# A change to a kernel

A Trainium2 kernel in Tile. Each change is traced through the code before it is run; then its result is given, and at the end why.

## The inputs

From the reference program:

~~~python
D_MODEL = 1024
BATCH = 1
SEQ = 512
DEPTH = 2
DEC_BATCH = 8
DEC_SEQ = 8
PAST_LEN = 4096
PAGE_SIZE = 128
N_MIXERS = 4
ALPHA = (2 * DEPTH) ** 0.25
BETA = (8 * DEPTH) ** -0.25
LN_EPS = 1e-5
RMS_EPS = 1e-5
S5_WIDTH = D_MODEL
S5_GROUP = 16
S5_GROUPS = S5_WIDTH // S5_GROUP
S5_STATE = 64
POOL_WIDTH = D_MODEL
POOL_WINDOWS = (2, 4, 8, 16)
POOL_GROUP = POOL_WIDTH // len(POOL_WINDOWS)
POOL_BUF = max(POOL_WINDOWS) - 1
CMLP_WIDTH = D_MODEL
CMLP_CHUNK = 128
CMLP_HEADS = 4
CMLP_HEAD_DIM = CMLP_WIDTH // CMLP_HEADS
SSD_INNER = 2 * D_MODEL
SSD_HEAD_DIM = 64
SSD_HEADS = SSD_INNER // SSD_HEAD_DIM
SSD_STATE = 128
SSD_GROUPS = 4
SSD_CONV = 4
SSD_CHUNK = 128
SSD_CONV_DIM = SSD_INNER + 2 * SSD_GROUPS * SSD_STATE
SSD_PROJ = SSD_INNER + SSD_CONV_DIM + SSD_HEADS
PEER_HEADS = 8
PEER_NKEYS = 128
PEER_EXPERTS = PEER_NKEYS * PEER_NKEYS
PEER_TOPK = 16
PEER_QDIM = 256
PEER_HALF = PEER_QDIM // 2
PEER_BLOCK = 128
kernel_name = 'hybrid_s5_pool_gmlp_ssd_peer_step'
~~~

The reference program's inputs, by name, type and shape:

~~~text
x_prompt: float32 [1, 512, 1024]
x_sample: float32 [8, 8, 1024]
state_s5_re: float32 [8, 64, 64]
state_s5_im: float32 [8, 64, 64]
state_pool: float32 [8, 15, 1024]
state_ssd_conv: float32 [8, 3, 3072]
state_ssd: float32 [8, 32, 64, 128]
s5_w_in: float32 [1024, 1024]
s5_a_re: float32 [64, 64]
s5_a_im: float32 [64, 64]
s5_log_dt: float32 [64]
s5_b_re: float32 [64, 64, 16]
s5_b_im: float32 [64, 64, 16]
s5_c_re: float32 [64, 16, 64]
s5_c_im: float32 [64, 16, 64]
s5_d: float32 [1024]
s5_w_glu: float32 [1024, 1024]
s5_b_glu: float32 [1024]
s5_w_out: float32 [1024, 1024]
pool_w_in: float32 [1024, 1024]
pool_w_grp: float32 [4, 256, 256]
pool_scale: float32 [1024]
pool_w_out: float32 [1024, 1024]
cmlp_w_in: float32 [1024, 2048]
cmlp_b_in: float32 [2048]
cmlp_ln_g: float32 [1024]
cmlp_ln_b: float32 [1024]
cmlp_w_s: float32 [4, 128, 128]
cmlp_b_s: float32 [4, 128]
cmlp_w_out: float32 [1024, 1024]
ssd_w_in: float32 [1024, 5152]
ssd_conv_w: float32 [4, 3072]
ssd_conv_b: float32 [3072]
ssd_dt_bias: float32 [32]
ssd_a_log: float32 [32]
ssd_d: float32 [32]
ssd_norm_g: float32 [2048]
ssd_w_out: float32 [2048, 1024]
ln1_g: float32 [2, 1024]
ln1_b: float32 [2, 1024]
ln2_g: float32 [2, 1024]
ln2_b: float32 [2, 1024]
peer_w_q: float32 [2, 1024, 2048]
peer_keys: float32 [2, 8, 2, 128, 128]
peer_u: float32 [2, 16384, 1024]
peer_v: float32 [2, 16384, 1024]
~~~

## The kernel

This version passes the check below. Parts that the changes do not touch are left out, as marked.

~~~python
from contextlib import ExitStack
import numpy as np
import concourse.bass as bass
import concourse.tile as tile
from concourse import mybir
F32 = mybir.dt.float32
F32R = mybir.dt.float32r
F16 = mybir.dt.float16
I32 = mybir.dt.int32
U32 = mybir.dt.uint32
AF = mybir.ActivationFunctionType
OP = mybir.AluOpType
# ... lines 13 to 15 left out
D = 1024
KD = 8
SEQ = 512
NB = 8
TS = 64
NT = SEQ + TS
NC = 72
ND = 384
NX = 640
ALPHA = float(4.0 ** 0.25)
EPS = 1e-5
MAGIC = 12582912.0
GS = 16384.0
STEP = -1.0
# ... lines 30 to 36 stand in the diff
OFF = [0, 16, 24, 29, 33, 36, 38, 40] + list(range(42, 50))
class Weights:
    def __init__(self, k, pool, srcs):
        self.k, self.pool, self.srcs = k, pool, srcs
        self.raw, self.hl = {}, {}
        self.nl = self.nh = self.ns = self.nu = 0
    def load(self, n):
        while self.nl < min(n, len(self.srcs)):
# ... lines 45 to 49 left out
    def high(self, n):
        while self.nh < min(n, len(self.srcs)):
            self.load(self.nh + 1)
            nk = self.srcs[self.nh][1]
            h = self.pool.tile([128, KD, 128], F32R, name="wh", bufs=2)
            self.k.nc.scalar.activation(h[:, :nk], self.raw[self.nh], AF.Copy)
            self.hl[self.nh] = [h]
            self.nh += 1
    def split(self, n):
        self.high(n)
        while self.ns < min(n, len(self.srcs)):
            nk = self.srcs[self.ns][1]
            h, l = self.hl[self.ns][0], self.pool.tile([128, KD, 128], F32R, name="wl", bufs=2)
            e = self.k.nc.gpsimd if self.srcs[self.ns][2:] else self.k.nc.vector
            e.tensor_tensor(l[:, :nk], self.raw.pop(self.ns), h[:, :nk].bitcast(F32), op=OP.subtract)
            self.hl[self.ns].append(l)
            self.ns += 1
    def next(self, ahead=1):
        self.split(self.nu + 1)
        self.load(self.nu + 3)
        w = self.hl.pop(self.nu)
        self.nu += 1
        return w
    def next_raw(self):
        if self.nh > self.nu:
            return None
        self.load(self.nu + 3)
        w = self.raw.pop(self.nu)
        self.nu += 1
        self.nh = self.ns = self.nu
# ... lines 80 to 85 left out
class K:
    def __init__(self, tc, I, O, dbg=None):
        self.tc, self.nc, self.I, self.O, self.dbg = tc, tc.nc, I, O, dbg or {}
        self.st, self.pre = {}, []
    def mm(self, out, lhsT, rhs, start, stop):
        self.nc.tensor.matmul(out, lhsT, rhs, start=start, stop=stop)
    def split(self, h, l, src):
        self.nc.scalar.activation(h, src, AF.Copy)
        self.nc.vector.tensor_tensor(l, src, h.bitcast(F32), op=OP.subtract)
    def pool(self, st, name, **kw):
        kw = dict(bufs=1, side="right", reuse_waits="tile") | kw
        return st.enter_context(self.tc.tile_pool(name=name, **kw))
    def ps(self):
        return self.psa.tile([128, 512], F32, name="pa")
    def psB(self):
        return self.psb.tile([128, 512], F32, name="pb")
    def run(self):
        with ExitStack() as ctx:
# ... lines 104 to 113 left out
            for layer in range(2):
                if layer:
                    srcs += [(I["pw_in"][m], KD) for m in range(KD)] + [(I["w_grp"][m], 2) for m in range(KD)]
                srcs += [(I["w_q"][layer, c], KD, "pool") for c in range(16)] + [(I["U"][layer, a], KD) for a in ORDER]
# ... lines 118 to 120 left out
            for layer in range(2):
                self.s5() if layer == 0 else self.pool_mixer()
                self.peer(layer)
    def consts(self):
        nc, c = self.nc, self.const
        V, G = nc.vector, nc.gpsimd
        it = c.tile([128, 128], I32, name="it")
        G.iota(it, pattern=[[1, 128]], base=0, channel_multiplier=-1)
        self.ident = c.tile([128, 128], F32, name="ident")
        V.tensor_scalar(self.ident, it, 0.0, None, op0=OP.is_equal)
        self.fold = c.tile([128, 128], F32, name="fold")
        V.tensor_scalar(it, it, 63, None, op0=OP.bitwise_and)
        V.tensor_scalar(self.fold, it, 0.0, None, op0=OP.is_equal)
# ... lines 134 to 136 left out
    def route_consts(self, c):
        nc = self.nc
        V, G = nc.vector, nc.gpsimd
        it2 = c.tile([128, 16], I32, name="it2")
        G.iota(it2, pattern=[[1, 16]], base=0, channel_multiplier=0)
        self.off = c.tile([128, 2, 16], F16, name="off")
        for r in range(16):
            G.memset(self.off[:, 0, r:r + 1], float(OFF[r]))
            G.memset(self.off[:, 1, r:r + 1], float(OFF[r] - (OFF[r - 1] if r else 0)))
        self.iota16 = c.tile([128, 16], F16, name="iota16")
        V.tensor_copy(self.iota16, it2)
    def passthrough(self):
# ... lines 149 to 161 left out
        for b in range(NB):
            Q.dma_start(O["ssd_s"][b].rearrange("h p n -> (h p) n"), I["state_ssd"][b].rearrange("h p n -> (h p) n"))
            yield
    def proj(self, outs, w, xh, xl, nk=KD, k0=0, ks=None):
        h, l = w
        for k in ks or range(nk):
            for i, (a, b) in enumerate(((h, xh), (h, xl), (l, xh))):
                for o, sl in outs:
                    self.mm(o, a[:, k, :], b[:, k0 + k, sl], k == 0 and i == 0, k == nk - 1 and i == 2)
    def exp_(self, out, x, p, tag):
        V = self.nc.vector
        n = x.shape[1]
        m, r, q = (p.tile([128, n], F32, name=f"{tag}{i}") for i in range(3))
        ti = p.tile([128, n], I32, name=f"{tag}i")
        yield V.tensor_scalar(r, x, 88.0, -87.0, op0=OP.min, op1=OP.max)
        yield V.tensor_scalar(m, r, 1.4426950408889634, MAGIC, op0=OP.mult, op1=OP.add)
        yield V.tensor_scalar(m, m, MAGIC, None, op0=OP.subtract)
        yield V.scalar_tensor_tensor(r, m, -0.693359375, r, op0=OP.mult, op1=OP.add)
        V.tensor_scalar(ti, m, 127.0, None, op0=OP.add)
        yield V.scalar_tensor_tensor(r, m, 2.12194440e-4, r, op0=OP.mult, op1=OP.add)
        V.tensor_scalar(ti, ti, 23, None, op0=OP.logical_shift_left)
        yield V.tensor_scalar(q, r, 1.0 / 40320, None, op0=OP.mult)
        for f in (5040.0, 720.0, 120.0, 24.0, 6.0, 2.0, 1.0):
            yield V.scalar_tensor_tensor(q, q, 1.0 / f, r, op0=OP.add, op1=OP.mult)
        yield V.scalar_tensor_tensor(out, q, 1.0, ti.bitcast(F32), op0=OP.add, op1=OP.mult)
    def sincos(self, sn, cs, ang, p):
        V = self.nc.vector
        n = ang.shape[1]
        m, r, z, s, c = (p.tile([128, n], F32, name=f"sc{i}") for i in range(5))
        yield V.tensor_scalar(m, ang, 0.15915494309189535, MAGIC, op0=OP.mult, op1=OP.add)
        yield V.tensor_scalar(m, m, MAGIC, None, op0=OP.subtract)
# ... lines 193 to 195 left out
        yield V.tensor_scalar(r, r, 0.5, None, op0=OP.mult)
        yield V.tensor_tensor(z, r, r, op=OP.mult)
# ... lines 198 to 205 left out
        V.scalar_tensor_tensor(s, s, 1.0, r, op0=OP.add, op1=OP.mult)
        yield V.scalar_tensor_tensor(c, c, -0.5, z, op0=OP.add, op1=OP.mult)
        V.scalar_tensor_tensor(cs, s, -2.0, s, op0=OP.mult, op1=OP.mult)
        yield V.tensor_scalar(c, c, 1.0, None, op0=OP.add)
        V.tensor_scalar(cs, cs, 1.0, None, op0=OP.add)
        yield V.scalar_tensor_tensor(sn, s, 2.0, c, op0=OP.mult, op1=OP.mult)
    def s5(self):
        tc, nc, I, O = self.tc, self.nc, self.I, self.O
        V, G, A, S = nc.vector, nc.gpsimd, nc.scalar, nc.sync
# ... lines 215 to 217 left out
        p2 = self.pool(R2, "s5c")
# ... lines 219 to 245 left out
        def powered(E, jobs, a, b, last):
            def args(e, w):
                n, k = e.stop - e.start, len(range(9)[w])
                sh = [128, n, k, 16]
# ... lines 250 to 258 left out
        def params():
            dt, mag, ang, sn, cs, lad = (small(k) for k in ("dt", "mag", "ang", "sn", "cs", "lad"))
            den, t1, t2 = (small(k) for k in ("den", "t1", "t2"))
# ... lines 262 to 285 left out
            for b in (1, 2, 4):
                sh = [128, b, 64]
# ... lines 288 to 300 left out
            fr, fi, lm = sn, cs, mag
# ... lines 302 to 373 left out
        for _ in par:
            pass
        R2.close()
        p2 = self.pool(R2, "s5d")
# ... lines 378 to 420 left out
        for h in range(2):
            rows, e = slice(64 * h, 64 * h + 64), slice(32 * h, 32 * h + 32)
# ... lines 423 to 425 left out
        for b in (1, 2, 4):
            sh = [128, b, 32]
# ... lines 428 to 439 left out
        def steps(jobs):
            ws = []
# ... lines 442 to 480 left out
        for q in range(4):
# ... lines 482 to 486 left out
            for g4 in range(0, 16, 4):
                o = self.ps()
                for a in range(4):
                    for h in range(2):
                        rows = slice(64 * h, 64 * h + 64)
# ... lines 492 to 495 left out
        for g0 in range(0, 64, 8):
# ... lines 497 to 507 left out
            if g0 % 16 == 8:
                gs = slice(g0 - 8, g0 + 8)
# ... lines 510 to 515 left out
        for st in (R4, R3, R2, R1, R0):
            st.close()
        per = self.per = self.ctx.enter_context(tc.tile_pool(name="per", bufs=1, side="right", reuse_waits="tile"))
# ... lines 519 to 523 left out
        p5 = L1.enter_context(tc.tile_pool(name="s5f", bufs=1, reuse_waits="tile"))
        gH = p5.tile([128, KD, NT], F32R, name="gH"); gL = p5.tile([128, KD, NT], F32R, name="gL")
# ... lines 526 to 535 left out
        def states():
            hf = HF.rearrange("p a r g -> p (a r) g")
            for a0, n in ((0, 2), (2, 4), (6, 4), (10, 4), (14, 4)):
# ... lines 539 to 543 left out
                for a in range(n):
                    nm = "s5_re" if a % 2 == 0 else "s5_im"
# ... lines 546 to 548 left out
        def gate(m, o):
# ... lines 550 to 584 left out
        gate(*last)
        L1.close()
        L0.close()
        self.out_proj(0)
        R0.close()
    def out_load(self, wsrc, layer, p):
# ... lines 591 to 595 left out
        ln = self.ln_load("ln1", layer, *(p.tile([128, D], F32, name=n) for n in ("gain", "bias")))
        self.wo = part, parts, ln, {}, p
    def out_split(self, n, p):
        part, parts, ln, hl, _ = self.wo
        while len(hl) < min(n, 16):
# ... lines 601 to 605 left out
            if len(parts) < 16:
                parts.append(part(len(parts)))
    def out_proj(self, layer):
        nc, I = self.nc, self.I
        oH, oL = self.xH, self.xL
        st = ExitStack()
        p = self.pool(st, f"wo{layer}")
        part, parts, ln, hl, _ = self.wo
        def res(tt):
            for half in range(2):
                o = self.ps()
                for k in range(KD):
                    self.out_split(8 * half + k + 3, p)
                    h, l = hl[8 * half + k]
                    a, b = oH[:, k, 128 * tt:128 * tt + 128], oL[:, k, 128 * tt:128 * tt + 128]
                    self.mm(o, a, h, k == 0, False)
                    self.mm(o, a, l, False, False)
                    self.mm(o, b, h, False, k == KD - 1)
                xs = self.x[:, tt, 512 * half:512 * half + 512]
                yield nc.vector.scalar_tensor_tensor(xs, xs, ALPHA, o, op0=OP.mult, op1=OP.add)
                yield self.stats(tt, half, p)
        self.norms(res, ln, p, lambda tt: None, True, False)
        if f"x1_{layer}" in self.dbg:
            nc.sync.dma_start(self.dbg[f"x1_{layer}"], self.x)
        st.close()
    def ln_load(self, name, layer, gain, bias):
        nc, I = self.nc, self.I
        nc.sync.dma_start(gain, I[name + "_g"][layer:layer + 1, :].to_broadcast([128, D]))
        nc.sync.dma_start(bias, I[name + "_b"][layer:layer + 1, :].to_broadcast([128, D]))
        return gain, bias
    def stats(self, tt, half, p):
        if half == 0:
            self.st[tt] = p.tile([128, 2, 6], F32, name=f"st{tt}")
        self.nc.vector.bn_stats(self.st[tt][:, half, :], self.x[:, tt, 512 * half:512 * half + 512])
    def layer_norm(self, tt, ln, p):
        V = self.nc.vector
        x = self.x[:, tt, :]
        v = p.tile([128, 5], F32, name="rs", bufs=2)
        ve, y, t, mv = v[:, 0:1], v[:, 1:2], v[:, 2:3], v[:, 3:5]
        yield V.bn_aggr(mv, self.st.pop(tt))
        yield V.tensor_scalar(ve, mv[:, 1:2], EPS, -0.5, op0=OP.add, op1=OP.mult)
        yi = y.bitcast(I32)
        yield V.scalar_tensor_tensor(x, x, mv[:, 0:1], ln[0], op0=OP.subtract, op1=OP.mult)
        yield V.tensor_scalar(yi, ve.bitcast(I32), 1, None, op0=OP.arith_shift_right)
        yield V.tensor_scalar(yi, yi, -1, 0x1ef759df, op0=OP.mult, op1=OP.add)
        for _ in range(3):
            yield V.scalar_tensor_tensor(t, y, ve, y, op0=OP.mult, op1=OP.mult)
            yield V.scalar_tensor_tensor(y, t, 1.5, y, op0=OP.add, op1=OP.mult)
        yield V.scalar_tensor_tensor(x, x, y, ln[1], op0=OP.mult, op1=OP.add)
    def early(self):
        w, o = self.W.next(), self.ps()
        self.proj([(o[:, :ND], slice(0, ND))], w, self.xH, self.xL)
        self.pre.append((w, o))
        if len(self.pre) == 1:
            self.W.ahead()
    def projected(self, n):
        if self.pre:
            w, o = self.pre.pop(0)
            outs = [(self.ps()[:, :NT - ND], slice(ND, NT))]
            self.proj(outs, w, self.xH, self.xL)
            outs.insert(0, (o[:, :ND], slice(0, ND)))
        else:
            outs = [(self.ps()[:, :b - a], slice(a, b)) for a, b in ((0, n), (n, NT))]
            self.proj(outs, self.W.next(), self.xH, self.xL)
        return outs
    def norms(self, res, ln, p, then, transposed, beside):
        run = {}
        def rest(tt):
            yield from self.layer_norm(tt, ln, p)
            then(tt)
            if transposed:
                yield from self.transpose_x(tt)
        for _ in res(0):
            pass
        for tt in range(5):
            a, b = rest(tt), res(tt + 1) if tt < 4 else iter(())
            c = run.pop(tt - 1, iter(()))
            for i, _ in enumerate(a):
                if beside:
                    next(b, None)
                if i in (0, 5, 7):
                    next(c, None)
                if i == 11:
                    break
            for _ in b:
                pass
            for _ in c:
                pass
            if transposed and tt > 2:
                self.early()
            run[tt] = a
        for _ in run[4]:
            pass
    def transpose_x(self, tt):
        cols = slice(128 * tt, 128 * tt + 128)
        q = []
        for k0 in (0, 4):
            q.append(self.psB())
            for k in range(4):
                self.nc.tensor.transpose(q[-1][:, 128 * k:128 * k + 128], self.x[:, tt, 128 * (k0 + k):128 * (k0 + k) + 128], self.ident)
            self.nc.scalar.activation(self.xH[:, k0:k0 + 4, cols], q[-1].rearrange("p (k t) -> p k t", k=4), AF.Copy)
        yield
        for k0, o in zip((0, 4), q):
            h = self.xH[:, k0:k0 + 4, cols]
            yield self.nc.vector.tensor_tensor(self.xL[:, k0:k0 + 4, cols], o.rearrange("p (k t) -> p k t", k=4), h.bitcast(F32), op=OP.subtract)
    def pool_mixer(self):
        tc, nc, I, O = self.tc, self.nc, self.I, self.O
        V, G, A, S = nc.vector, nc.gpsimd, nc.scalar, nc.sync
        st, st2 = ExitStack(), ExitStack()
        po_ = self.pool(st, "pmo")
        oH, oL = self.xH, self.xL
        sc = po_.tile([128, KD], F32, name="sc")
        S.dma_start(sc, I["pool_scale"])
        p = self.pool(st2, "pm")
        cp = p.tile([128, KD, 16 + SEQ], F32, name="cp")
        cs = p.tile([128, KD, NB, 24], F32, name="cs")
        sp = p.tile([128, KD, NB, 15], F32, name="sp")
# ... lines 723 to 725 left out
        S.dma_start(O["pool_s"][:, 0:7, :], I["state_pool"][:, 8:15, :])
        G.memset(cp[:, :, :16], 0.0)
        G.memset(cs[:, :, :, 0:1], 0.0)
        G.tensor_copy(cs[:, :, :, 1:16], sp)
        cf = p.tile([128, 16], F32, name="cf")
        rc = p.tile([128, 4, 16], F32, name="rc")
        V.tensor_copy(cf, ci)
        for g in range(4):
# ... lines 734 to 741 stand in the diff
                cur = src
# ... lines 743 to 756 stand in the diff
                w_ = n if buf is cp else TS
                sp_ = pH[:, ms, dst0:dst0 + w_], pL[:, ms, dst0:dst0 + w_], po
                out.append(lambda sp_=sp_: self.split(*sp_))
            return out
        late = []
        for m in range(KD):
            outs = self.projected(ND)
            self.W.ahead()
            (a, _), (b, _) = outs
            A.activation(cp[:, m, 16:16 + ND], a, AF.Copy)
            A.activation(cp[:, m, 16 + ND:], b[:, :SEQ - ND], AF.Copy)
# ... lines 768 to 774 stand in the diff
                for h in range(2):
                    o = self.ps()
                    for a in range(4):
                        m = 4 * h + a
                        t = cp[:, m, SEQ:]
                        if sample:
                            t = p.tile([128, TS], F32, name="rt", bufs=2)
                            G.tensor_copy(t.rearrange("p (b t) -> p b t", b=NB), cs[:, m, :, 16:])
                        nc.tensor.transpose(o[:n, 128 * a:128 * a + 128], t, self.ident)
                    A.activation(row[:n, 512 * h:512 * h + 512], o[:n, :], AF.Copy)
                if not sample:
                    S.dma_start(O["pool_p"][0], row[1:16, :])
                else:
                    for b in range(NB):
                        S.dma_start(O["pool_s"][b, 7:15, :], row[8 * b:8 * b + 8, :])
# ... lines 790 to 796 stand in the diff
            if m == 6:
                rows()
                self.out_split(WS[1], po_)
            w = self.W.next()
            o = [self.ps(), self.ps()]
            self.proj([(o[0], slice(0, SEQ)), (o[1][:, :TS], slice(SEQ, NT))], w, pH, pL, nk=2, k0=2 * (m // 2))
            self.W.ahead()
            s_ = sc[:, m:m + 1]
            A.activation(oH[:, m, :SEQ], o[0], AF.Copy, scale=s_)
            V.scalar_tensor_tensor(oL[:, m, :SEQ], o[0], s_, oH[:, m, :SEQ].bitcast(F32), op0=OP.mult, op1=OP.subtract)
            o2 = o[1][:, None, :TS].to_broadcast([128, 2, TS])
            h2, l2 = (t[:, m, SEQ:].rearrange("p (r t) -> p r t", r=2) for t in (oH, oL))
            A.activation(h2, o2, AF.Copy, scale=s_)
            V.scalar_tensor_tensor(l2, o2, s_, h2.bitcast(F32), op0=OP.mult, op1=OP.subtract)
        st2.close()
        self.out_proj(1)
        st.close()
# ... lines 814 to 825 stand in the diff
        xT = p2.tile([128, KD, ND], F32, name="xT")
        G.tensor_tensor(xT, self.xH[:, :, :ND].bitcast(F32), self.xL[:, :, :ND].bitcast(F32), op=OP.add)
        pr = self.pool(rk, "pr")
        it = pr.tile([128, 128], I32, name="it")
# ... lines 830 to 837 stand in the diff
        def kload(q):
            kraw[q] = pq.tile([128, 4, 128], F32, name="kraw", bufs=2)
            S.dma_start(kraw[q], I["keysT"][layer][:, 4 * q:4 * q + 4])
        def ksplit(q):
            h = pq.tile([128, 4, 128], F32R, name="kH", bufs=2); l = pq.tile([128, 4, 128], F32R, name="kL", bufs=2)
            self.split(h, l, kraw[q])
            khl[q] = (h, l)
        kload(0)
        kload(1)
        def scores(c, qH, qL):
            o = [self.psB(), self.psB()]
            kH, kL = khl[c // 4]
            sc = pq.tile([128, 5, 128], F32, name="sc", bufs=3)
            for tt in range(5):
                ts = slice(128 * tt, 128 * tt + 128)
                d = o[tt // 4][:, 128 * (tt % 4):128 * (tt % 4) + 128]
                for i, (a, b) in enumerate(((qH, kH), (qH, kL), (qL, kH))):
                    self.mm(d, a[:, ts], b[:, c % 4, :], i == 0, i == 2)
            A.activation(sc[:, :4].rearrange("p a b -> p (a b)"), o[0], AF.Copy)
# ... lines 857 to 863 stand in the diff
            self.W.ahead()
            if c % 4 == 0:
                ksplit(c // 4)
                if c // 4 + 2 < 4:
                    kload(c // 4 + 2)
            if layer == 0:
                next(self.pt, None)
            if prev:
                s_ = (c - 1, scores(c - 1, *prev))
            qH = pq.tile([128, NX], F32R, name="qH", bufs=2); qL = pq.tile([128, NX], F32R, name="qL", bufs=2)
            for o, cols in outs:
                n = min(SEQ, cols.stop) - cols.start
                self.split(qH[:, cols.start:cols.start + n], qL[:, cols.start:cols.start + n], o[:, :n])
                if cols.stop > SEQ:
                    self.split(*(t[:, SEQ:].rearrange("p (r t) -> p r t", r=2) for t in (qH, qL)),
# ... lines 879 to 893 stand in the diff
                a0 = a // NA * NA
                S.dma_start(t.rearrange("p k a t -> p k (a t)"), GD[:, :, a0:a0 + NA, :].rearrange("k b a t -> b k (a t)"))
                Gt[a // NA] = t
            return Gt[a // NA][:, :, a % NA, :]
        def vload(n):
            if n < 128 and n not in vraw:
                t = pv[0].tile([128, D], F32, name="vr", bufs=3)
                S.dma_start(t, I[f"peer_v{layer}"][128 * n:128 * n + 128, :])
# ... lines 902 to 915 stand in the diff
        def spill():
            n, o = last
            g = p2.tile([128, ND], F32, name="g", bufs=3)
            A.activation(g, o[:, :ND], AF.Gelu_apprx_tanh)
            A.dma_start(SD[ORDER[n]], g)
        while not done or NP < NPL:
            credit += CR[len(pv)]
            o = self.psB()
            w = self.W.next_raw()
            if w is None:
                self.proj([(o[:, :ND], slice(0, ND))], self.W.next(), self.xH, self.xL)
            else:
                for k in range(KD):
                    self.mm(o[:, :ND], w[:, k, :], xT[:, k, :], k == 0, k == KD - 1)
# ... lines 930 to 933 left out
            if self.gready:
                gcredit += GC[len(pv)]
            while gcredit >= 1:
                next(gs, None)
                gcredit -= 1
                credit -= 1.25
                pulled += 1
            while credit > 0 and not done:
                c = next(bg, None)
                if c is None:
# ... lines 944 to 950 left out
        print('NP', NP, pulled)
        before = pulled
        rt.close()
        pe = self.pool(ct, "pe")
        pe2.append(self.pool(ct, "pe2"))
        gtile(0)
        ab = [self.ps() for _ in range(6)]
        spilled = set(ORDER[:NP])
        seq = [("s" if a in spilled else "f", a) for a in range(128)]
        sraw, vhl = {}, {}
        def gload(n):
            if n < 128 and seq[n][0] == "s" and seq[n][1] not in sraw:
                g = pe2[0].tile([128, ND], F32, name="gs", bufs=2)
                S.dma_start(g, SD[seq[n][1]])
                sraw[seq[n][1]] = g
        def vsplit(n):
            if n < 128 and n not in vhl:
                h = pe.tile([128, D], F32R, name="vh", bufs=2)
                l = pe.tile([128, D], F32R, name="vl", bufs=2)
                self.split(h, l, vraw[n])
                vhl[n] = (h, l)
        def sstep():
            w = self.W.next()
            o = self.psB()
            self.proj([(o[:, :ND], slice(0, ND))], w, self.xH, self.xL)
            self.W.ahead()
            g = pe.tile([128, ND], F32, name="g", bufs=PRE + 1)
            A.activation(g, o[:, :ND], AF.Gelu_apprx_tanh)
            return g
        def weights(n, g):
            a = seq[n][1]
            v = g.rearrange("p (k t) -> p k t", k=12)
            V.tensor_tensor(v[:, :10], v[:, :10], gtile(a), op=OP.mult)
            for k in (10, 11):
                V.tensor_tensor(v[:, k], v[:, k], kept[k][:, a], op=OP.mult)
# ... lines 986 to 999 stand in the diff
                gload(n)
        fr = {}
        fn = [n for n in range(128) if seq[n][0] == "f"]
        nxt = PRE
        for n in fn[:PRE]:
            fr[n] = sstep()
        vsplit(0)
        wt = weights(0, fr.pop(0) if seq[0][0] == "f" else sraw.pop(seq[0][1]))
        for n in range(128):
            vload(n + 3)
            gload(n + 2)
            vsplit(n + 1)
# ... lines 1012 to 1028 stand in the diff
                    o = ab[2 * tt + h]
                elif tt == 3:
                    o = acc[:, 0, 512 * h:512 * h + 512]
                else:
                    o = self.ps()
                    self.mm(o, self.fold, acc[:, 1, 512 * h:512 * h + 512], True, True)
                yield V.scalar_tensor_tensor(xs, xs, ALPHA, o, op0=OP.mult, op1=OP.add)
                yield self.stats(tt, h, pe)
        self.norms(ffn, ln, pe, lambda tt: None if layer == 0 else S.dma_start(self.O["y"][:, tt], self.x[:, tt]), layer == 0, True)
        if f"x2_{layer}" in self.dbg:
# ... lines 1039 to 1044 stand in the diff
        for s, v, i in sets:
            V.max(v[:, 0:8], s)
        for s, v, i in sets:
            V.max_index(i[:, 0:8], v[:, 0:8], s)
        for s, v, i in sets:
            V.match_replace(s, v[:, 0:8], s, -3.0e38)
        for s, v, i in sets:
# ... lines 1052 to 1091 stand in the diff
        stg = None
        ph = self.pool(st, "hots")
        pl = begin()
        def hots(i):
            ts = slice(8 * i, 8 * i + 8)
            bcs = lambda t: t[:, None, ts].to_broadcast(sh)
            Bm = ph.tile(sh, F16, name="Bm", bufs=2); Am = ph.tile(sh, F16, name="Am", bufs=1)
            AH = ph.tile(sh, F16, name="AH", bufs=2); AL = ph.tile(sh, F16, name="AL", bufs=2)
            V.tensor_tensor(Bm, self.iota8, bcs(i2T), op=OP.is_equal)
            V.tensor_tensor(Am, self.iota8, bcs(i1T), op=OP.is_equal)
            V.tensor_tensor(AH, Am, bcs(gH), op=OP.mult)
            V.tensor_tensor(AL, Am, bcs(gL), op=OP.mult)
            return Bm, AH, AL
        prev = None
        for i in range(49):
            new = hots(i) if i < 48 else None
            if i:
# ... lines 1109 to 1111 left out
                for t4 in range(2):
                    o = self.ps()
                    for t in range(4):
                        d = o[:, 128 * t:128 * t + 128]
                        self.mm(d, Bm[:, :, 4 * t4 + t], AH[:, :, 4 * t4 + t], True, False)
                        self.mm(d, Bm[:, :, 4 * t4 + t], AL[:, :, 4 * t4 + t], False, True)
                    t0 = 8 * ((i - 1) % 4) + 4 * t4
                    A.activation(stg[:, :, t0:t0 + 4].rearrange("p a t -> p t a"), o.rearrange("p (t a) -> p t a", t=4), AF.Copy, scale=1.0 / GS)
                if i % 4 == 0:
                    if i // 4 <= 10:
                        S.dma_start(GD[i // 4 - 1], stg)
                    else:
                        kept[i // 4 - 1] = stg
            prev = new
# ... lines 1126 to 1138 stand in the diff
            n = 16 // (a0 + 1)
            sh = [128, n8, na, n]
            o = OFF[a0]
# ... lines 1142 to 1197 stand in the diff
        for u, n in ((0, 128), (1, 64)):
            for j0 in range(0, n, 16):
                for j in range(j0, j0 + 16):
                    t = rows(I[f"peer_u{layer}"], u, j)
                    V.scalar_tensor_tensor(t, t, 1.0, self.x[:, 3 + u], op0=OP.mult, op1=OP.mult, accum_out=act[:, u, j:j + 1])
                    yield
                sl = act[:, u, j0:j0 + 16]
                A.activation(sl, sl, AF.Gelu_apprx_tanh)
                V.tensor_tensor(sl, sl, ggate[:, u, j0:j0 + 16], op=OP.mult)
                for j in range(j0, j0 + 16):
                    t = rows(I[f"peer_v{layer}"], u, j)
                    w = act[:, u, j:j + 1]
                    if j == 0:
                        V.tensor_scalar(acc[:, u], t, w, None, op0=OP.mult)
                    else:
                        V.scalar_tensor_tensor(acc[:, u], t, w, acc[:, u], op0=OP.mult, op1=OP.add)
                    yield
def prep(inputs):
    a = {k: np.asarray(v) for k, v in inputs.items()}
    C = np.ascontiguousarray
    X = np.concatenate([a["x_prompt"][0], a["x_sample"].reshape(TS, D)], 0)
# ... lines 1219 to 1222 left out
    r["x0"] = C(X2.reshape(5, 128, D).transpose(1, 0, 2))
    wu = lambda w: C(w.reshape(w.shape[0] // 128, 128, w.shape[1] // 128, 128).transpose(2, 1, 0, 3))
    wv = lambda w: C(w.reshape(KD, 128, 2, 512).transpose(2, 0, 1, 3))
    r["w_in"] = wu(a["s5_w_in"]); r["w_glu"] = wu(a["s5_w_glu"]); r["w_out"] = wv(a["s5_w_out"])
    pe = lambda v: v.reshape((32, 2) + v.shape[1:]).transpose((2, 1, 0) + tuple(range(3, v.ndim + 1))).reshape((64, 64) + v.shape[2:])
# ... lines 1228 to 1233 left out
    h0 = np.stack([a["state_s5_re"], a["state_s5_im"]], 1).reshape(NB, 2, 32, 128)
    r["h0"] = C(h0.transpose(3, 0, 1, 2).reshape(128, NB * 64))
    col = lambda v: C(v.reshape(KD, 128).T)
    r["s5_b_glu"] = col(a["s5_b_glu"])
    r["s5_d"] = C(np.broadcast_to(a["s5_d"].reshape(32, 2, 1, 16), (32, 2, 4, 16)).reshape(32, 128).T)
# ... lines 1239 to 1241 left out
    r["pool_st"] = C(a["state_pool"].reshape(NB, 15, KD, 128).transpose(3, 2, 0, 1))
# ... lines 1243 to 1251 left out
OUTS = {
    "y": (128, 5, D), "s5_re_p": (1, 64, 64), "s5_im_p": (1, 64, 64), "pool_p": (1, 15, D),
    "conv_p": (1, 3, 3072), "ssd_p": (1, 32, 64, 128), "s5_re_s": (NB, 64, 64), "s5_im_s": (NB, 64, 64),
    "pool_s": (NB, 15, D), "conv_s": (NB, 3, 3072), "ssd_s": (NB, 32, 64, 128),
}
def kernel(**inputs):
    import concourse.bacc as bacc
    from concourse.bass_utils import run_bass_kernel_spmd
    arrays = prep(inputs)
    nc = bacc.Bacc("TRN2", target_bir_lowering=False, num_devices=1)
    I = {n: nc.dram_tensor("in_" + n, v.shape, mybir.dt.from_np(v.dtype), kind="ExternalInput").ap() for n, v in arrays.items()}
    O = {n: nc.dram_tensor("out_" + n, v, F32, kind="ExternalOutput").ap() for n, v in OUTS.items()}
# ... lines 1264 to 1267 left out
    y = g["y"].transpose(1, 0, 2).reshape(NX, D)
    return (y[:SEQ].reshape(1, SEQ, D), y[SEQ:NT].reshape(NB, 8, D), g["s5_re_p"], g["s5_im_p"], g["pool_p"], g["conv_p"],
            g["ssd_p"], g["s5_re_s"], g["s5_im_s"], g["pool_s"], None, g["conv_s"], g["ssd_s"])
~~~

## The check

Each version is built for the chip and then run in the instruction-level simulator with its race detector on. The run must end, and the outputs must be finite and agree with the reference within bounds. A version can fail by a data race, a semaphore race, a deadlock, NaN or inf, wrong values, a read of memory that it has not written, or a refusal by the build. The simulator fills memory that was never written with NaN and refuses most reads of bytes that still belong to an earlier tile. Tile gives a tile its slot at its first write; tiles of one tag take their slots in the order in which the code first writes them, while other ready work may be reordered; a deadlock over slots is found when the kernel is built.

## Change 1, to the kernel above

~~~diff
--- before.py
+++ after.py
@@ -30,7 +30,8 @@
 NG = 12
 CR0, CR, GC, PRE = -10.0, (7.5, 7.5), (2.25, 2.25), 1
 NPL = 44
-XB, WS, WG = 5, (3, 2), 2
+XB, WS, WG, LEFT = 5, (3, 2), 3, 0
+PA = 5
 VL = (43, 44, 45)
 ORDER = [a for a in range(128) if (a + 1) * NPL // 128 > a * NPL // 128]
 ORDER += [a for a in range(128) if a not in ORDER]
@@ -734,8 +735,8 @@
             V.tensor_scalar(rc[:, g, :], cf, float(2 << g), None, op0=OP.min)
         V.reciprocal(rc, rc)
         pH = p.tile([128, KD, NT], F32R, name="pH"); pL = p.tile([128, KD, NT], F32R, name="pL")
-        def windows(g):
-            ms, out = slice(2 * g, 2 * g + 2), []
+        def windows(g, m0, nm):
+            ms, out = slice(m0, m0 + nm), []
             for buf, n, dst0 in ((cp, SEQ, 0), (cs, 8, SEQ)):
                 sh = [128, 2, 16 + SEQ] if buf is cp else [128, 2, NB, 24]
                 src, cut = buf[:, ms], lambda t, a, b: t[:, :, a:b] if buf is cp else t[:, :, :, a:b]
@@ -743,14 +744,14 @@
                 for j in range(g + 1):
                     d = 1 << j
                     lo = 16 - ((2 << g) - (2 << j))
-                    nx = p.tile(sh, F32, name=f"win{dst0}", bufs=2)
+                    nx = p.tile(sh, F32, name=f"win{dst0}", bufs=2)[:, :nm]
                     V.tensor_tensor(cut(nx, lo, 16 + n), cut(cur, lo, 16 + n), cut(cur, lo - d, 16 + n - d), op=OP.add)
                     cur = nx
-                po = p.tile([128, 2, n] if buf is cp else [128, 2, NB, n], F32, name=f"po{dst0}", bufs=2)
+                po = p.tile([128, 2, n] if buf is cp else [128, 2, NB, n], F32, name=f"po{dst0}", bufs=2)[:, :nm]
                 V.scalar_tensor_tensor(po, cut(cur, 16, 16 + n), 1.0 / (2 << g), cut(src, 16, 16 + n), op0=OP.mult, op1=OP.subtract)
                 if buf is cp:
-                    t = p.tile([128, 2, 16], F32, name="po16", bufs=2)
-                    V.tensor_tensor(t, cur[:, :, 16:32], rc[:, g:g + 1, :].to_broadcast([128, 2, 16]), op=OP.mult)
+                    t = p.tile([128, 2, 16], F32, name="po16", bufs=2)[:, :nm]
+                    V.tensor_tensor(t, cur[:, :, 16:32], rc[:, g:g + 1, :].to_broadcast([128, nm, 16]), op=OP.mult)
                     V.tensor_tensor(po[:, :, :16], t, src[:, :, 16:32], op=OP.subtract)
                 else:
                     po = po.rearrange("p m b t -> p m (b t)")
@@ -768,7 +769,7 @@
             A.activation(cs[:, m, :, 16:], b[:, SEQ - ND:].rearrange("p (b t) -> p b t", b=NB), AF.Copy)
             for f in late:
                 f()
-            late = windows(m // 2) if m % 2 and m < 7 else []
+            late = windows(m // 2, m - 1, 2) if m % 2 and m < 7 else windows(3, 6, 1) if m == 6 else []
         def rows():
             for sample, n in ((False, 16), (True, TS)):
                 row = p.tile([TS, D], F32, name="row", bufs=1)
@@ -790,7 +791,7 @@
         self.out_load(I["pw_out"], 1, po_)
         for m in range(KD):
             if m == WG:
-                late = windows(3)
+                late = windows(3, 7, 1)
             if m == 5:
                 for f in late:
                     f()
@@ -814,12 +815,13 @@
     def peer(self, layer):
         tc, nc, I = self.tc, self.nc, self.I
         V, G, A, S = nc.vector, nc.gpsimd, nc.scalar, nc.sync
-        st, rt, rk, rq, ct = (ExitStack() for _ in range(5))
+        st, rt, rk, rq, ct, lg = (ExitStack() for _ in range(6))
         pg = self.pool(st, "pg")
         gidx = pg.tile([128, 2, 128], I32, name="gidx")
         ggate = pg.tile([128, 2, 128], F32, name="ggate")
         acc = pg.tile([128, 2, D], F32, name="acc")
-        gs = self.gather(layer, pg, gidx, ggate, acc)
+        pgr = []
+        gs = self.gather(layer, pg, pgr, gidx, ggate, acc)
         GD = self.dram.tile([10, 128, 128, 32], F32, name=f"GD{layer}")
         SD = self.dram.tile([128, 128, ND], F32, name=f"SD{layer}")
         p2 = self.pool(rt, "pr2")
@@ -830,8 +832,20 @@
         G.iota(it, pattern=[[1, 128]], base=0, channel_multiplier=0)
         self.iota8 = p2.tile([128, 128, 8], F16, name="iota8")
         A.activation(self.iota8, it[:, :, None].to_broadcast([128, 128, 8]), AF.Copy)
-        tv = pr.tile([128, 5, 16, 16], F32, name="tv")
-        ti = pr.tile([128, 5, 16, 16], U32, name="ti")
+        tops_ = [[pr.tile([128, 2, 5, 4, 16] if q < 2 else [128, 5, 8, 16], dt, name=f"{n}{q}") for q in (0, 2)]
+                 for n, dt in (("tv", F32), ("ti", U32))]
+        tv, ti = (lambda tt, c, t=t: t[0][:, c // 4, tt, c % 4] if c < 8 else t[1][:, tt, c - 8] for t in tops_)
+        LG = ExitStack()
+        kept, pv, pe2, Gt, vraw = {}, [], [], {}, {}
+        def begin():
+            pv.append(self.pool(LG, "pv", side="left"))
+            return pv[0]
+        def ending(i):
+            if i in VL:
+                vload(VL.index(i))
+        self.gready, self.half = False, 0
+        ps2 = self.pool(rk, "st2")
+        bg = self.routing(tops_, p2, pr, ps2, rk, gidx, ggate, GD, kept, begin, ending)
         pq = self.pool(rq, "pq")
         kraw, khl = {}, {}
         self.zp = pq
@@ -857,7 +871,7 @@
             A.activation(sc[:, 4], o[1][:, :128], AF.Copy)
             return sc
         def tops(c, sc):
-            self.top16([(sc[:, tt], tv[:, tt, c], ti[:, tt, c]) for tt in range(5)])
+            self.top16([(sc[:, tt], tv(tt, c), ti(tt, c)) for tt in range(5)])
         prev = prev2 = None
         for c in range(16):
             outs = self.projected(NT // 2)
@@ -879,15 +893,18 @@
                                o[:, None, n:].to_broadcast([128, 2, TS]))
             if prev2:
                 tops(*prev2)
+                if c > 5:
+                    for _ in range(PA):
+                        if self.half == 0:
+                            next(bg)
             prev2 = s_ if prev else None
             prev = (qH, qL)
         s_ = (15, scores(15, *prev))
         tops(*prev2)
         tops(*s_)
         rq.close()
-        LG = ExitStack()
-        NA, pv, pe2 = 4, [], []
-        kept, Gt, vraw = {}, {}, {}
+        pgr.append(self.pool(lg, "grow", side="left"))
+        NA = 4
         def gtile(a):
             if a // NA not in Gt:
                 t = pe2[0].tile([128, 10, NA, 32], F32, name="Gt", bufs=2)
@@ -902,14 +919,6 @@
                 vraw[n] = t
                 if n > 2:
                     gtile(n)
-        def begin():
-            pv.append(self.pool(LG, "pv", side="left"))
-            return pv[0]
-        def ending(i):
-            if i in VL:
-                vload(VL.index(i))
-        bg = self.routing(tv, ti, p2, rk, gidx, ggate, GD, kept, begin, ending)
-        self.gready = False
         pulled, nsteps = 0, 384
         credit, gcredit, done = CR0, 0.0, False
         NP, last = 0, None
@@ -986,14 +995,14 @@
             wh = pe2[0].tile([128, ND], F32R, name="wwh", bufs=2); wl = pe2[0].tile([128, ND], F32R, name="wwl", bufs=2)
             self.split(wh, wl, g)
             return wh, wl
-        def vprod(n, w):
-            wh, wl = w
-            h, l = vhl.pop(n)
+        def vprod(ns, ws):
             for tt in range(3):
                 ts = slice(128 * tt, 128 * tt + 128)
-                for i, (a, b) in enumerate(((wh, h), (wh, l), (wl, h))):
-                    for q in range(2):
-                        self.mm(ab[2 * tt + q], a[:, ts], b[:, 512 * q:512 * q + 512], n == 0 and i == 0, n == 127 and i == 2)
+                for n, (wh, wl) in zip(ns, ws):
+                    h, l = vhl[n]
+                    for i, (a, b) in enumerate(((wh, h), (wh, l), (wl, h))):
+                        for q in range(2):
+                            self.mm(ab[2 * tt + q], a[:, ts], b[:, 512 * q:512 * q + 512], n == 0 and i == 0, n == 127 and i == 2)
         for n in range(3):
             vload(n)
             if n < 2:
@@ -1012,17 +1021,20 @@
             if nxt < len(fn) and fn[nxt - PRE + 1] <= n + 2:
                 fr[fn[nxt]] = sstep()
                 nxt += 1
-            vprod(n, wt)
+            if n < 126:
+                vprod((n,), (wt,))
             if n + 1 < 128:
                 kind, a = seq[n + 1]
-                wt = weights(n + 1, fr.pop(n + 1) if kind == "f" else sraw.pop(a))
-            while pulled < before + (nsteps - before) * (n + 1) / 128:
+                old, wt = wt, weights(n + 1, fr.pop(n + 1) if kind == "f" else sraw.pop(a))
+            if n == 126:
+                vprod((126, 127), (old, wt))
+            while pulled < min(nsteps - LEFT, before + (nsteps - before) * (n + 1) / 128):
                 next(gs, None)
                 pulled += 1
-        for _ in gs:
-            pass
         ln = self.ln_load("ln2", layer, *(pv[0].tile([128, D], F32, name="vr", bufs=3) for _ in range(2)))
         def ffn(tt):
+            if tt == 4:
+                yield from gs
             for h in range(2):
                 xs = self.x[:, tt, 512 * h:512 * h + 512]
                 if tt < 3:
@@ -1039,6 +1051,7 @@
             S.dma_start(self.dbg[f"x2_{layer}"], self.x)
         ct.close()
         LG.close()
+        lg.close()
         st.close()
     def top16(self, sets):
         V = self.nc.vector
@@ -1052,40 +1065,45 @@
             V.max(v[:, 8:16], s)
         for s, v, i in sets:
             V.max_index(i[:, 8:16], v[:, 8:16], s)
-    def routing(self, tv, ti, p, rk, gidx, ggate, GD, kept, begin, ending):
+    def routing(self, tops, p, pr, p2, rk, gidx, ggate, GD, kept, begin, ending):
         nc = self.nc
         V, A, S = nc.vector, nc.scalar, nc.sync
-        i1T = p.tile([128, ND], F16, name="i1T"); i2T = p.tile([128, ND], F16, name="i2T")
-        gH = p.tile([128, ND], F16, name="gH"); gL = p.tile([128, ND], F16, name="gL")
         st = ExitStack()
-        p2 = self.pool(st, "st2")
-        r = {}
+        out = [pr.tile([128, 5, 128], F32, name=n) for n in ("i1", "i2", "gate")]
+        tv, ti = tops
+        for g in range(2):
+            yield from self.stage2(tv[0][:, g], ti[0][:, g], p2, [t[:, :, 32 * g:32 * g + 32] for t in out])
+        self.half = 1
+        unit = lambda ts: self.stage2(tv[1][:, ts], ti[1][:, ts], p2, [t[:, ts, 64:] for t in out])
+        i1, i2, gate = out
+        yield from unit(slice(3, 5))
         for u in range(2):
-            yield from self.stage2(tv[:, 3 + u:4 + u], ti[:, 3 + u:4 + u], 1, p2, r)
             f = p2.tile([128, 128], F32, name="idf")
-            V.scalar_tensor_tensor(f, r["i1"][:, 0], 128.0, r["i2"][:, 0], op0=OP.mult, op1=OP.add)
+            V.scalar_tensor_tensor(f, i1[:, 3 + u], 128.0, i2[:, 3 + u], op0=OP.mult, op1=OP.add)
             if u == 0:
                 V.tensor_copy(gidx[:, 0], f)
-                V.tensor_copy(ggate[:, 0], r["gate"][:, 0])
+                V.tensor_copy(ggate[:, 0], gate[:, 3])
             else:
                 for q in range(2):
                     rows = slice(64 * q, 64 * q + 64)
                     V.tensor_copy(gidx[rows, 1, :64], f[rows, rows])
-                    V.tensor_copy(ggate[rows, 1, :64], r["gate"][rows, 0, rows])
-            self.gready = True
-            yield 0.8
-        for tt in range(3):
-            yield from self.stage2(tv[:, tt:tt + 1], ti[:, tt:tt + 1], 1, p2, r)
+                    V.tensor_copy(ggate[rows, 1, :64], gate[rows, 4, rows])
+        self.gready = True
+        yield 1.6
+        i1T = p.tile([128, ND], F16, name="i1T"); i2T = p.tile([128, ND], F16, name="i2T")
+        gH = p.tile([128, ND], F16, name="gH"); gL = p.tile([128, ND], F16, name="gL")
+        for t0, t1 in ((0, 2), (2, 3)):
+            yield from unit(slice(t0, t1))
             yield STEP
-            o = self.ps()
-            for a, t in enumerate((r["i1"], r["i2"], r["gate"])):
-                nc.tensor.transpose(o[:, 128 * a:128 * a + 128], t[:, 0], self.ident)
-            ts = slice(128 * tt, 128 * tt + 128)
-            A.activation(i1T[:, ts], o[:, 0:128], AF.Copy)
-            A.activation(i2T[:, ts], o[:, 128:256], AF.Copy)
-            A.activation(gH[:, ts], o[:, 256:384], AF.Copy, scale=GS)
-            V.scalar_tensor_tensor(gL[:, ts], o[:, 256:384], GS, gH[:, ts], op0=OP.mult, op1=OP.subtract)
-        st.close()
+            for tt in range(t0, t1):
+                o = self.ps()
+                for a, t in enumerate(out):
+                    nc.tensor.transpose(o[:, 128 * a:128 * a + 128], t[:, tt], self.ident)
+                ts = slice(128 * tt, 128 * tt + 128)
+                A.activation(i1T[:, ts], o[:, 0:128], AF.Copy)
+                A.activation(i2T[:, ts], o[:, 128:256], AF.Copy)
+                A.activation(gH[:, ts], o[:, 256:384], AF.Copy, scale=GS)
+                V.scalar_tensor_tensor(gL[:, ts], o[:, 256:384], GS, gH[:, ts], op0=OP.mult, op1=OP.subtract)
         rk.close()
         yield STEP
         sh = [128, 128, 8]
@@ -1126,13 +1144,14 @@
             ending(i)
             yield 2.4
         st.close()
-    def stage2(self, tv, ti, nt, p, out):
+    def stage2(self, tv, ti, p, out):
         nc = self.nc
         V, A = nc.vector, nc.scalar
-        n8 = 8 * nt
-        T = lambda n, w, dt=F32: p.tile([128, 8, w], dt, name=n)[:, :n8]
+        nt, nh = tv.shape[1], tv.shape[2] // 2
+        n8 = nt * nh
+        T = lambda n, w, dt=F32: p.tile([128, 10, w], dt, name=n)[:, :n8]
         v = tv.rearrange("p t (h s) k -> p (t h) s k", s=2)
-        ids = p.tile([128, 8, 2, 16], F16, name="ids")[:, :n8]
+        ids = p.tile([128, 10, 2, 16], F16, name="ids")[:, :n8]
         V.tensor_copy(ids, ti.rearrange("p t (h s) k -> p (t h) s k", s=2))
         cand = T("cand", 50)
         for a0, na in ((0, 1), (1, 1), (2, 1), (3, 1), (4, 1), (5, 3), (8, 8)):
@@ -1142,56 +1161,59 @@
             V.tensor_tensor(cand[:, :, o:o + na * n].rearrange("p h (a b) -> p h a b", b=n),
                             v[:, :, 0, a0:a0 + na, None].to_broadcast(sh), v[:, :, 1, None, 0:n].to_broadcast(sh), op=OP.add)
         bs, bj = T("bs", 16), T("bj", 16, U32)
-        yield 1.2 * nt
+        x = n8 / 8
+        yield 1.2 * x
         for h in range(0, n8, 4):
-            self.top16([(cand[:, g], bs[:, g], bj[:, g]) for g in range(h, h + 4)])
-            yield 2.5
+            n = min(4, n8 - h)
+            self.top16([(cand[:, g], bs[:, g], bj[:, g]) for g in range(h, h + n)])
+            yield 0.62 * n
         gt, sm = T("gt", 16), T("sm", 1)
-        V.tensor_tensor(gt, bs, bs[:, :, 0:1].to_broadcast([128, n8, 16]), op=OP.subtract)
-        A.activation(gt, gt, AF.Exp)
         jf = T("jf", 16, F16)
         V.tensor_copy(jf, bj)
+        V.tensor_tensor(gt, bs, bs[:, :, 0:1].to_broadcast([128, n8, 16]), op=OP.subtract)
+        dI = T("dI", 16, F16)
+        V.tensor_copy(dI[:, :, 0], ids[:, :, 0, 0])
+        V.tensor_tensor(dI[:, :, 1:], ids[:, :, 0, 1:], ids[:, :, 0, :15], op=OP.subtract)
+        yield 0.7 * x
         sh = [128, n8, 16, 16]
-        rep, hot, prod = (p.tile([128, 8, 16, 16], F16, name=k)[:, :n8] for k in ("rep", "hot", "prod"))
+        rep, hot, prod = (p.tile([128, 10, 16, 16], F16, name=k)[:, :n8] for k in ("rep", "hot", "prod"))
+        A.activation(rep, jf[:, :, :, None].to_broadcast(sh), AF.Copy)
+        A.activation(gt, gt, AF.Exp)
+        heads = lambda t: t.rearrange("p (t h) k -> p t h k", t=nt)
+        flat = lambda t: t.rearrange("p (t h) k -> p t (h k)", t=nt)
         def total(t, o):
             n = 16
             while n > 2:
                 n //= 2
                 V.tensor_tensor(t[:, :, :, :n], t[:, :, :, :n], t[:, :, :, n:2 * n], op=OP.add)
-                yield 0.6 * nt * n / 8
-            V.tensor_tensor(o, t[:, :, :, 0], t[:, :, :, 1], op=OP.add)
-        A.activation(rep, jf[:, :, :, None].to_broadcast(sh), AF.Copy)
-        dI = T("dI", 16, F16)
-        V.tensor_copy(dI[:, :, 0], ids[:, :, 0, 0])
-        V.tensor_tensor(dI[:, :, 1:], ids[:, :, 0, 1:], ids[:, :, 0, :15], op=OP.subtract)
+                yield 0.6 * x * n / 8
+            V.tensor_tensor(o, *(flat(t[:, :, :, i]) for i in (0, 1)), op=OP.add)
+        cb = lambda t: t[:, None, None, :].to_broadcast(sh)
+        V.tensor_tensor(hot, rep, cb(self.off[:, 0]), op=OP.is_ge)
+        b = T("b", 16, F16)
+        V.tensor_tensor(prod, hot, cb(self.off[:, 1]), op=OP.mult)
+        yield 2.3 * x
+        yield from total(prod, flat(b))
+        V.tensor_tensor(b, jf, b, op=OP.subtract)
         V.tensor_reduce(sm, gt, axis=X, op=OP.add)
         V.reciprocal(sm, sm)
-        yield 1.2 * nt
-        cb = lambda t: t[:, None, None, :].to_broadcast(sh)
-        V.tensor_tensor(hot, rep, cb(self.off[:, 0]), op=OP.is_ge)
-        i1, i2, b = T("i1", 16), T("i2", 16), T("b", 16, F16)
-        V.tensor_tensor(prod, hot, cb(self.off[:, 1]), op=OP.mult)
-        yield 2.3 * nt
-        yield from total(prod, b)
-        V.tensor_tensor(b, jf, b, op=OP.subtract)
+        V.tensor_tensor(out[2].rearrange("p t (h k) -> p t h k", k=16), heads(gt), heads(sm).to_broadcast([128, nt, nh, 16]), op=OP.mult)
+        yield 0.6 * x
         A.activation(rep, b[:, :, :, None].to_broadcast(sh), AF.Copy)
-        V.tensor_tensor(gt, gt, sm.to_broadcast([128, n8, 16]), op=OP.mult)
         V.tensor_tensor(prod, hot, dI[:, :, None, :].to_broadcast(sh), op=OP.mult)
-        yield 1.5 * nt
-        yield from total(prod, i1)
+        yield 1.2 * x
+        yield from total(prod, out[0])
         V.tensor_tensor(hot, rep, cb(self.iota16), op=OP.is_equal)
         V.tensor_tensor(prod, hot, ids[:, :, 1, None, :].to_broadcast(sh), op=OP.mult)
-        yield 2.3 * nt
-        yield from total(prod, i2)
-        f = lambda t: t.rearrange("p (t h) k -> p t (h k)", t=nt)
-        out.update(i1=f(i1), i2=f(i2), gate=f(gt))
+        yield 2.3 * x
+        yield from total(prod, out[1])
         yield 0.3
-    def gather(self, layer, p, gidx, ggate, acc):
+    def gather(self, layer, p, pr, gidx, ggate, acc):
         nc, I = self.nc, self.I
         V, A = nc.vector, nc.scalar
         act = p.tile([128, 2, 128], F32, name="gact")
         def rows(table, u, j):
-            t = p.tile([128, D], F32, name="grow", bufs=6)
+            t = pr[0].tile([128, D], F32, name="grow", bufs=6)
             nc.gpsimd.indirect_dma_start(out=t, out_offset=None, in_=table,
                                          in_offset=bass.IndirectOffsetOnAxis(ap=gidx[:, u, j:j + 1], axis=0))
             return t
~~~

### Trace

1. Diff hunks in order.
- Constants: `WG` 2 to 3, new `LEFT = 0`, `PA = 5`.
- `windows(g, m0, nm)`: tags win0/win512, po0/po512, po16 keep their shapes and are cut to `nm`; reads cp, cs and rc; callers at m = 1, 3 and 5, at m == 6 and at m == WG.
- `peer`: new stack `lg`, list `pgr`; tv and ti become two tiles each, `[128,2,5,4,16]` for c < 8 and `[128,5,8,16]` for c >= 8; pool st2 is opened in `rk` before pq; `bg` is made early.
- `tops` writes through `tv(tt, c)`; the c loop pulls `bg` up to `PA` times per trip when c > 5.
- Pool grow, side left, opened after `rq.close()`.
- `vprod(ns, ws)`: rows 126 and 127 merged, tt outermost, PSUM tiles `ab`.
- Leftover gather moved into `ffn(4)`; `lg.close()`.
- `routing`: two all-tile units over heads 0 to 3, then units over tile slices for heads 4 to 7; i1, i2, gate are full tiles in pr.
- `stage2`: sizes 8 to 10, several steps reordered, results written to slices.
- `gather`: grow tiles come from `pr[0]`.

2. `windows`. At m = 6 in the first loop, `windows(3, 6, 1)` reads cp and cs row 6, written just above. Its lambdas run at m = 7, and `late` is then `[]`. At m = WG = 3 of the second loop, `windows(3, 7, 1)` reads row 7, complete since the first loop. Its lambdas run at m == 5. The first reader of pH rows 6 and 7 is the projection at m == 6 with k0 = 6. Every nx, po and t is cut by `[:, :nm]`, and the rc broadcast is `[128, nm, 16]`. With nm = 1 the shapes agree: `src` is `buf[:, 6:7]` and `cur` is one row. This closes.

3. Layout of the top-16 tiles. For c = 5 the write goes to `t[0][:, 1, tt, 1]`; for c = 13 to `t[1][:, tt, 5]`. `stage2(tv[0][:, g], ...)` receives `[128,5,4,16]`: nt = 5, nh = 2, n8 = 10, which fills the dimension 10 exactly. In `p t (h s) k -> p (t h) s k` the t stride is 64 elements and the h stride 32, so (t h) merges. The output slice `32 * g` to `32 * g + 32` is two heads of 16, which matches. `unit(slice(3,5))` has nt = 2, nh = 4, n8 = 8, output columns 64 to 127. The shapes hold.

4. Which columns are ready at each trip c? Trip 0 leaves `prev2` None. Trip 1 sets prev2 = (0, ...). Trip 2 runs `tops` for 0. In general trip c runs `tops` for c - 2, before the new pulls. Trip 6 is the first with pulls. It has finished columns 0 to 4, and unit g = 0 needs 0 to 3, so that start is safe.

5. Yields of one `stage2` with n8 = 10:
- after cand: 1;
- `for h in range(0, n8, 4)`, h = 0, 4, 8: 3, running 4;
- `0.7 * x`: 5; `2.3 * x`: 6;
- `total` with n = 8, 4, 2: 3, running 9;
- `0.6 * x`: 10; `1.2 * x`: 11; `total`: 14;
- `2.3 * x`: 15; `total`: 18; `0.3`: 19.

So unit g = 0 takes pulls 1 to 19. Trips 6, 7, 8 and 9 hold pulls 1-5, 6-10, 11-15 and 16-20. Pull 20 leaves unit 0 and starts unit 1, which copies ti columns 4 to 7. Trip 9 has just executed `tops` for 7. Unit 1 therefore reads only written columns, with nothing to spare.

6. Where does the second unit end, and does the guard stop in time? Unit 1 yields at pulls 20 to 38. Trips 10, 11, 12 and 13 hold pulls 21-25, 26-30, 31-35 and 36-40. Pull 38 returns unit 1's `yield 0.3`, and `self.half` is still 0. The guard `if self.half == 0: next(bg)` is tested before pull 39, so pull 39 is made.

Inside pull 39 the g loop ends, `self.half = 1` is set, and no yield follows. The generator goes straight on to `yield from unit(slice(3, 5))`, which enters `stage2` and runs to its first `yield 1.2 * x`. The flag only prevents pull 40.

7. What pull 39 reads. It issues `V.tensor_copy(ids, ti.rearrange(...))` on `ti[1][:, 3:5]`, all eight columns, that is c = 8 to 15. The cand additions then read the same columns of `tv[1]`. At trip 13 `tops` has run for columns up to 11 only. Column 12 is written at trip 14, 13 at trip 15, and 14 and 15 after the loop by `tops(*prev2)` and `tops(*s_)`.

Columns 4 to 7 of tv2 and ti2 thus have no writer before the read in program order, and dependencies follow program order. The later `tops` writes are held back as writes after reads, so no scheduling repairs this. In layer 0 these tiles are fresh.

8. Could another writer cover those bytes? The tiles tv2 and ti2 get their slot at the write for c = 8. Only `tops` writes them; no memset exists. On the right side those bytes lie where closed pools (the s5 and out-projection tiles) may have stood, or were never written. In both cases the read is of bytes this tile does not own as written.

9. Remaining places, briefly.
- `vprod`: at n = 126 `vsplit(127)` has run, `old` is row 126's pair, and both pairs fit in bufs=2. The start flag stays on n == 0 and the stop flag on n == 127. This closes.
- `gather`: it is a generator whose first `next` comes after `pgr.append`, so `pr[0]` exists.
- Pool order: grow is opened on the left before pv, and `LG.close()` precedes `lg.close()`.
- `ffn(4)`: `yield from gs` precedes the read of `acc[:, 1]`, but `acc[:, 0]` is read at tt = 3. Gather unit 0 ends after 256 of 384 pulls, and LEFT = 0 makes the loop reach 384. This closes.
- Space: st2 (about 20 KiB) now lives beside pq (about 30 KiB). The left-out pools keep the total from being formed.
- `idf`, and `gidx` through it, read `i1[:, 3 + u]` and `i2[:, 3 + u]`, and `ggate` reads `gate`, after both halves have been written.

10. Weighing. The overrun of pull 39 is certain on every schedule and comes in layer 0 at c = 13, before any gather. Its first instruction is the ids copy from `ti[1]`, whose columns 12 to 15 are unwritten. The simulator should report an unwritten or stale read there. NaN or inf through cand or the float16 cast ranks second. A space refusal ranks third. The forecast is a read of memory not yet written.

Verdict before the run: it reads memory that it has not written, or goes out of bounds (chance of passing: 4 in 100).

### Result

The version read memory that it had not written, or went out of bounds.

~~~text
RuntimeError: Attempt to read data for sbuf tensor ti2_3208 (id: 329) accessed memory that's potentially conflicting with
  - wol13_2744 (line 604, 
~~~

## Trying a fix

Steps 6 and 7 found this: pull 39 sets `self.half = 1` and runs on into `unit(slice(3, 5))`. There `ti2_3208` is `ti[1]`, read before columns 12 to 15 are written, over bytes of `wol13_2744`; line 604 belongs to that tile, and the message is cut there.

~~~diff
--- before.py
+++ after.py
@@ -1075,4 +1075,5 @@
             yield from self.stage2(tv[0][:, g], ti[0][:, g], p2, [t[:, :, 32 * g:32 * g + 32] for t in out])
         self.half = 1
+        yield 0.0
         unit = lambda ts: self.stage2(tv[1][:, ts], ti[1][:, ts], p2, [t[:, ts, 64:] for t in out])
         i1, i2, gate = out
~~~

Pull 39, in trip 13, now sets the flag and stops at the new yield, so the guard refuses pull 40. Pull 40 comes after `tops(*s_)`, when all sixteen columns are written. Trips 6 to 15 offer 50 pulls, so the zero is discarded there. The first cost of 1.2 moves into the credit loop, a slight change of interleaving. A later slot deadlock or stale read remains possible, though the recount of units, windows and `vprod` shows none. Chance of passing: 87 in 100.

The patched version passed the check.

The run confirms the repair in the simulator; it does not show a chip's behaviour, as the patched version was not run on one. The patch cures the fault: the third unit now starts only in the credit loop, after every column has its writer. It gives up no valid overlap. No further place needs mending, though the second unit still starts in trip 9, whose `tops` writes column 7, the last that it reads: it could start four pulls sooner, but not in an earlier trip. The hunks were not tested singly.

## Why change 1 failed

The check's rule decides: most reads of bytes that still belong to an earlier tile are refused, and this read of `ti[1]` was one of them. Dependencies follow program order, so a read placed before its writer gets no wait for it. Before the change `bg` was first pulled after `tops(*s_)`, with every column written.

A chip would be harmed: stale bytes would stand for the last two heads' top-16 values and indices in tiles 3 and 4, and so for the gather indices (not run).

The trace in hindsight. The forecast was right, and by the real cause. Steps 5 and 6 decided it, by the yield count and the flag that is set with no yield behind it; step 7 named the first bad read. The result bears out the ranking in step 10: the run ended at the refused read, not at a NaN, and the build did not refuse for space. Step 8's guess that old out-projection bytes might lie there fits the message. The space doubt in step 9, left open because pools are omitted, is settled by the runs: this build got as far as the simulator, and the patched version, with the same pools, passed. The trace named no second fault, and none showed.

To carry over. When a generator is advanced early under a flag that it sets itself, count its yields and check that one stands between setting the flag and the first read of data not yet produced. Compare that read with what the caller has written at that trip.
